# A change to a kernel

A Trainium2 kernel in raw Bass. Each change is traced through the code before it is run; then its result is given, and at the end why.

## The inputs

From the reference program:

~~~python
D_MODEL = 1024
BATCH = 1
SEQ = 1024
DEPTH = 1
DEC_BATCH = 8
DEC_SEQ = 8
PAST_LEN = 2048
PAGE_SIZE = 128
H_ATT = 8
DH_ATT = 64
H_IDX = 8
D_IDX = 64
TOPK_MAX = 256
Q_BLOCK = 128
LRU_W = 512
LRU_BLOCKS = 8
LRU_BS = LRU_W // LRU_BLOCKS
CONV_W = 4
LRU_C = 8.0
H_MEM = 4
DH_MEM = 128
N_MEM = 256
D_FF = 2816
N_BRANCH = 3
EPS = 1e-6
IN_SIZES = (H_ATT * DH_ATT, H_ATT * DH_ATT, H_ATT * DH_ATT, H_IDX * D_IDX, D_IDX, H_IDX,
            LRU_W, LRU_W, H_MEM * DH_MEM, N_BRANCH * D_MODEL)
D_IN = sum(IN_SIZES)
kernel_name = "hybrid_dsa_rglru_memxattn_macaron_step"
~~~

The reference program's inputs, by name, type and shape:

~~~text
x_prompt: float32 [1, 1024, 1024]
x_sample: float32 [8, 8, 1024]
cache_k: float32 [1, 160, 128, 8, 64]
cache_v: float32 [1, 160, 128, 8, 64]
cache_kidx: float32 [1, 160, 128, 64]
page_table: int32 [8, 16]
cache_mem_k: float32 [1, 8, 256, 4, 128]
cache_mem_v: float32 [1, 8, 256, 4, 128]
state_conv: float32 [1, 8, 3, 512]
state_h: float32 [1, 8, 512]
mem_prompt: float32 [1, 256, 1024]
norm_ffn1_g: float32 [1, 1024]
w_ffn1_in: float32 [1, 1024, 5632]
w_ffn1_out: float32 [1, 2816, 1024]
norm_mix_g: float32 [1, 1024]
w_in: float32 [1, 1024, 6728]
q_norm_g: float32 [1, 64]
k_norm_g: float32 [1, 64]
w_attn_o: float32 [1, 512, 1024]
conv_w: float32 [1, 4, 512]
conv_b: float32 [1, 512]
lru_wa: float32 [1, 8, 64, 64]
lru_ba: float32 [1, 512]
lru_wi: float32 [1, 8, 64, 64]
lru_bi: float32 [1, 512]
lru_lambda: float32 [1, 512]
w_lru_o: float32 [1, 512, 1024]
norm_mem_g: float32 [1, 1024]
w_mem_kv: float32 [1, 1024, 1024]
mem_q_norm_g: float32 [1, 128]
mem_k_norm_g: float32 [1, 128]
w_mem_o: float32 [1, 512, 1024]
w_out: float32 [1, 1024, 1024]
norm_ffn2_g: float32 [1, 1024]
w_ffn2_in: float32 [1, 1024, 5632]
w_ffn2_out: float32 [1, 2816, 1024]
~~~

## The kernel

This version passes the check below. Parts that the changes do not touch are left out, as marked.

~~~python
from contextlib import ExitStack, contextmanager
import numpy as np
import concourse.bass as bass
from concourse import mybir
F32 = mybir.dt.float32
F32R = mybir.dt.float32r
BF16 = mybir.dt.bfloat16
I32 = mybir.dt.int32
ALU = mybir.AluOpType
ACT = mybir.ActivationFunctionType
AX = mybir.AxisListType
P = 128
SEQ = 1024
DEC_B = 8
DEC_T = 8
NS = DEC_B * DEC_T
# ... lines 17 to 20 left out
H = 8
DH = 64
HD = H * DH
PAGE = 128
PAGES = 16
PAST = PAGE * PAGES
N_KEYS = PAST + DEC_T
TOPK = 256
H_MEM = 4
N_MEM = 256
# ... lines 31 to 51 left out
    def at(self, name, shape, dt, offset):
        self.n += 1
        return self.nc.alloc_sbuf_tensor_at(f"{name}_{self.n}", shape, dt, offset=offset)
# ... lines 55 to 57 left out
    def sem(name):
        given.append(nc.alloc_semaphore(name=name))
        return given[-1]
# ... lines 61 to 63 left out
AT_H = 16512
AT_W = AT_H + 2 * KT * NT * 4
AT_C = AT_W + 9 * 4096
AT_X = AT_C + 4096
AT_A = AT_X + KT * NT * 4
AT_END = 229344
AT_B = AT_END - 14592
def transposes_pe(pe, nc, jobs, ident, bank, ready, evicted, done):
    for n, job in enumerate(jobs):
        for sem, value in job["needs"]:
# ... lines 74 to 76 left out
        at = 0
        for src in job["src"]:
            rows, cols = src.shape
            mm = pe.transpose(bank[n % len(bank)][0:cols, at:at + rows], src, ident[0:rows, 0:rows])
            at += job.get("step", rows)
        mm.then_inc(done, 1)
def transposes_evict(eng, copy, jobs, which, bank, done, evicted):
    for n, job in enumerate(jobs):
        if n % 2 != which:
            continue
        eng.wait_ge(done, n + 1)
# ... lines 88 to 90 left out
        self.bank, self.x, self.chunks, self.gain, self.ones, self.hi, self.lo = bank, x, chunks, gain, ones, hi, lo
# ... lines 92 to 140 left out
        self.bank, self.x, self.gain, self.ones, self.hi, self.lo = bank, x, gain, ones, hi, lo
# ... lines 142 to 144 left out
        self.after = scratch + 2 * NT * 4
# ... lines 146 to 236 left out
def products(pe, out, w_hi, w_lo, a_hi, a_lo, ks, start, stop, flip=False):
    n = len(ks)
    for i, (kw, ka) in enumerate(ks):
        for j, (w, a) in enumerate(((w_hi, a_hi), (w_hi, a_lo), (w_lo, a_hi))):
            left, right = (a(ka), w(kw)) if flip else (w(kw), a(ka))
            mm = pe.matmul(out, left, right, start=(start and i == 0 and j == 0),
# ... lines 243 to 247 left out
        self.bank, self.norm, self.x, self.h_hi, self.h_lo = bank, norm, x, h_hi, h_lo
# ... lines 249 to 291 left out
    def unit(self, pe, i, u, before=None, after=None):
# ... lines 293 to 387 left out
        bank, sg, up, pr, rs = self.bank, self.sg, self.up, self.pr, self.norm.rs
# ... lines 389 to 440 left out
def decoder_step(nc, I, O):
    ctx = ExitStack()
    with ctx:
        mem = Memory(nc)
        bank_t = ctx.enter_context(nc.psum_tensor("bank", [P, 8, 512], F32))
        bank = [bank_t[:, b, :] for b in range(8)]
        h_hi = mem.at("h_hi", [P, KT, NT], F32R, AT_H)
        h_lo = mem.at("h_lo", [P, KT, NT], F32R, AT_H + KT * NT * 4)
        raw = mem.at("raw", [P, 3, 1024], F32, AT_W)
        w_hi = mem.at("w_hi", [P, 3, 1024], F32R, AT_W + 3 * 4096)
        w_lo = mem.at("w_lo", [P, 3, 1024], F32R, AT_W + 6 * 4096)
        x = mem.at("x", [P, KT, NT], F32, AT_X)
        ident = mem.at("ident", [P, P], F32, AT_C)
        ones = mem.at("ones", [P, P], F32, AT_C + 512)
        ones_half = mem.at("ones_half", [P, P], F32, AT_C + 1024)
        ident16 = mem.at("ident16", [P, P], BF16, AT_C + 1536)
        par = mem.at("par", [P, N_ROWS], F32, AT_C + 1792)
        def column(name, k=0, n=1):
            return par[:, ROWS[name] + k:ROWS[name] + k + n]
        misc = dict(cb=mem.at("cb", [P, P], F32, AT_C + 2208), cb16=mem.at("cb16", [P, P], BF16, AT_C + 2720),
                    t8=mem.at("t8", [P, DEC_T], F32, AT_C + 2976), cb8=mem.at("cb8", [NS, DEC_T], F32, AT_C + 3008),
                    b8=mem.at("b8", [NS, NS], F32, AT_C + 3040),
# ... lines 463 to 469 stand in the diff
        scratch = {name: dram(f"kept_{name}", (n, P, NT)) for name, n in
                   (("q", 4), ("k", 4), ("qm", 4), ("lx", 4), ("lg", 4), ("y", 4), ("g", 24))}
        with phase(nc) as sem:
            norm1 = RootedWhole(sem, mem, bank[6:8], x, column("g_ffn1", 0, KT), ones, h_hi, h_lo, "_ffn1",
                                AT_A + 36864, AT_END - 1024)
            feed1 = Feed(sem, mem, bank, norm1, x, h_hi, h_lo, raw, w_hi, w_lo, I["w_ffn1_in"][0], I["w_ffn1_out"][0],
                         "_ffn1")
            set_sp, set_pool, set_boxes, set_before, set_act, set_dve, set_constants = setup_and_feed(
                nc, sem, mem, bank, feed1, x, ident, ones, ones_half, ident16, par, misc, I)
            norm_mix = NormBehind(sem, mem, [bank[0], bank[1], bank[3]], feed1, x, column("g_mix", 0, KT), ones, h_hi,
                                  h_lo, "_mix", AT_END - 21504)
            mix_sp, mix_pool, mix_pe, mix_act, mix_dve, mix_after_down, mix_next = mixing_inputs(
                nc, sem, mem, bank, feed1, norm_mix, x, x_kept, h_hi, h_lo, raw, w_hi, w_lo, ident, I, O, scratch,
                bias, bias_s, rep, misc, column)
# ... lines 484 to 511 left out
        qT = mem.at("qT", [P, 4, NT], F32, AT_H)
# ... lines 513 to 516 left out
        rq = mem.at("rq", [P, 8, 12], F32, AT_B - 512)
        with phase(nc) as sem:
            keys_and_heads(nc, sem, mem, bank, ident, ones, column, raw, w_hi, w_lo, qT, kT, qmT, mkT, mv, rq, I, O,
                           scratch, mix_next)
        with phase(nc) as sem:
            attention(nc, sem, mem, bank, bank_t, ident, ident16, qT, kT, qmT, mkT, mv, rq, bias, bias_s, rep, I, O)
        with phase(nc) as sem:
# ... lines 524 to 527 left out
            mg_sp, mg_pool, mg_pe, mg_act, mg_dve, mg_before, mg_ring_free = merge(
                nc, sem, mem, bank, feed2, x, raw, w_hi, w_lo, qT, qmT, x_kept, I, scratch)
            res_sp, res_after_down, res_pe, res_act, res_dve = results(nc, sem, mem, bank, feed2, x, ident, O)
# ... lines 531 to 556 left out
def setup_and_feed(nc, sem, mem, bank, feed, x, ident, ones, ones_half, ident16, par, misc, I):
# ... lines 558 to 567 left out
    turned = sem("turned")
    evicted = [sem("evicted_act"), sem("evicted_dve")]
# ... lines 570 to 578 left out
    jobs = [dict(src=[prow[:, :]], dst=par[:, :], psum=lambda b: b[:, 0:N_ROWS],
                 needs=[(made, 3), (rows_loaded, 16 * (len(params) + 4))])]
    for t, (t0, w) in enumerate(TT):
        for half in range(2):
            jobs.append(dict(
                src=[xin[0:w, t, (4 * half + q) * P:(4 * half + q + 1) * P] for q in range(4)],
# ... lines 585 to 591 left out
    def turn(pe, n):
# ... lines 593 to 597 left out
        at = 0
        for src in job["src"]:
            rows, cols = src.shape
            mm = pe.transpose(slot(n)[0:cols, at:at + rows], src, ident[0:rows, 0:rows])
            at += rows
        mm.then_inc(turned, 1)
    def evict(eng, copy, n):
        job = jobs[n]
        eng.wait_ge(turned, n + 1)
        copy(job["dst"], job["psum"](slot(n))).then_inc(evicted[n % 2], 1)
    last_job = (6, 12, 18)
    def on_sp(sp):
        for r, n, src in params:
            sp.dma_start(prow[r:r + n, :], src).then_inc(rows_loaded, 16)
# ... lines 612 to 615 left out
    def on_pool(pool):
        pool.memset(ident[:, :], 0.0).then_inc(cleared, 1)
# ... lines 618 to 620 left out
        for m in (ident, ident16):
            pool.affine_select(out=m[:, :], in_=m[:, :], compare_op=ALU.not_equal, fill=1.0, base=0,
                               pattern=[[-1, P]], channel_multiplier=1).then_inc(made, 1)
    def boxes(pool):
# ... lines 625 to 632 left out
        pool.affine_select(out=b8v, in_=b8v, compare_op=ALU.is_ge, fill=0.0, base=0,
                           pattern=[[-8, DEC_B], [0, DEC_T]], channel_multiplier=1).then_inc(boxed, 1)
        pool.wait_ge(boxed, 1)
        pool.affine_select(out=b8v, in_=b8v, compare_op=ALU.is_ge, fill=0.0, base=7,
                           pattern=[[8, DEC_B], [0, DEC_T]], channel_multiplier=-1).then_inc(boxed, 1)
# ... lines 638 to 676 left out
    def constants(dve):
# ... lines 678 to 683 left out
        for e in range(2):
            dve.tensor_copy(misc["spread"][DH:DH + H, e * NS:(e + 1) * NS].rearrange("p (h t) -> p h t", h=H),
                            ident[DH:DH + H, DH:DH + H].unsqueeze(2).to_broadcast([H, H, DEC_T]))
        for e in range(2):
            rows = slice(e * NS, (e + 1) * NS)
            dve.tensor_reduce(t8[rows, :], ident[rows, rows].rearrange("p (b t) -> p t b", b=DEC_B), AX.X, ALU.add)
# ... lines 690 to 694 left out
def results(nc, sem, mem, bank, feed, x, ident, O):
    rows = mem.at("rows", [P, 9, D], F32, AT_H)
    turned, evicted = sem("y_turned"), sem("y_evicted")
# ... lines 698 to 702 left out
    def turn(pe, m):
# ... lines 704 to 707 left out
        for q in range(4):
            mm = pe.transpose(bank[m % 3][0:w, q * P:(q + 1) * P], x[:, 4 * half + q, t0:t0 + w], ident[:, :])
        mm.then_inc(turned, 1)
    def by_dve(m, eng):
        if m >= 10 and m % 2:
            eng.wait_ge(evicted_dve, (m - 10) // 2 + 1)
        else:
            eng.wait_ge(evicted, m + 1 if m < 10 else 10 + (m - 10) // 2 + 1)
# ... lines 716 to 727 left out
    def evict(eng, copy, m, sem_):
        t, half = divmod(m, 2)
        w = TT[t][1]
        eng.wait_ge(turned, m + 1)
# ... lines 732 to 748 left out
        self.bank, self.feed, self.x, self.gain, self.ones, self.hi, self.lo = bank, feed, x, gain, ones, hi, lo
# ... lines 750 to 826 left out
class Indexer:
    def __init__(self):
# ... lines 829 to 833 left out
        for i in self.order[:-1]:
            keys = (i + 1) * P
            mine = [(i, h, k0, min(512, keys - k0)) for h in range(H) for k0 in range(0, keys, 512)]
# ... lines 837 to 849 left out
def mixing_inputs(nc, sem, mem, bank, feed, norm, x, x_kept, h_hi, h_lo, raw, w_hi, w_lo, ident, I, O, scratch, bias, bias_s, rep, misc, column):
# ... lines 851 to 862 left out
    turn_of = {n: m for m, n in enumerate(staged)}
    at = AT_X
    def place(name, shape, dt, size):
        nonlocal at
        t = mem.at(name, shape, dt, at)
        at += (size + 31) // 32 * 32
        assert at <= AT_B
        return t
    stage = place("stage", [P, 2, 9 * P], F32, 2 * 9 * P * 4)
    S_s = place("S_s", [NS, PAST + DEC_T], F32, (PAST + DEC_T) * 4)
# ... lines 873 to 877 left out
    table = place("table", [1, DEC_B * PAGES], I32, DEC_B * PAGES * 4)
    qi_s = place("qi_s", [P, DEC_B, 2, H, DEC_T], F32, 2 * DEC_B * NS * 4)
# ... lines 880 to 885 left out
    qq = place("qq", [P, H, P], F32R, H * P * 4)
    kw_rows = place("kw_rows", [P, 9, DH + H], F32, 9 * (DH + H) * 4)
# ... lines 888 to 890 left out
    at_late = AT_X + 9216 + (PAST + DEC_T) * 4
# ... lines 892 to 898 left out
    xs = later("xs", [P, DEC_B, 3 + DEC_T], 88 * 4)
# ... lines 900 to 920 left out
    evicted = sem("mix_evicted")
# ... lines 922 to 936 left out
    def dst_of(n):
        kind, j, _ = units[n]
        s = turn_of[n] % 2
# ... lines 940 to 948 left out
    for n in staged:
        s = turn_of[n] % 2
# ... lines 951 to 974 left out
    def on_sp(sp):
        def store(n):
            for dst, src in dst_of(n):
                sp.dma_start(dst, src).then_inc(stored[turn_of[n] % 2], 16)
        for n in range(N + 3):
# ... lines 980 to 1016 left out
            if n - 3 in turn_of:
# ... lines 1018 to 1036 left out
    def on_pool(pool):
        def kidx_pages(job):
# ... lines 1039 to 1041 left out
            for g in range(4):
                at = b * PAGES + 4 * c + g
# ... lines 1044 to 1094 left out
    def on_pe(pe):
        def sample_turn(job):
# ... lines 1097 to 1101 left out
            for g in range(2):
                mm = pe.transpose(bank[7][:, g * P:(g + 1) * P],
                                  kx[:, job % 8, 2 * g:2 * g + 2, :].rearrange("p g d -> p (g d)"), ident[:, :])
            mm.then_inc(kx_turned, 1)
        def sample_dots(job):
            b = job % DEC_B
            pe.wait_ge(kx_copied, job + 1)
            if job == 0:
                pe.wait_ge(qi_placed, 2 * H)
# ... lines 1111 to 1129 left out
        def new_sum():
            pe.wait_ge(srelu, ix.sample_jobs + 1)
            pe.wait_ge(s_evicted, 4)
            for b in range(DEC_B):
                mm = pe.matmul(bank[5][0:NS, 0:DEC_T], wsel[0:NS, b, 0, :], relu_s[0:NS, 0, 8 * b:8 * b + 8],
# ... lines 1135 to 1147 left out
        def turn_v(n):
# ... lines 1149 to 1155 left out
            for g, (a, b) in enumerate(V_TILES):
                for t in range(a, b):
                    t0, w = TT[t]
                    mm = pe.transpose(bank[3 + g][0:w, (t - a) * P:(t - a + 1) * P], vt[:, j % 2, t0:t0 + w],
                                      ident[:, :])
                mm.then_inc(v_turned, 1)
        def turn_states():
            pe.wait_ge(state_in, 16)
            for j in range(LT):
                mm = pe.transpose(bank[7][:, j * 24:(j + 1) * 24], state[:, j * P:(j + 1) * P], ident[0:24, 0:24])
            mm.then_inc(state_turned, 1)
        def turn_tails():
            pe.wait_ge(scanned, LT)
            for j in range(LT):
                mm = pe.transpose(bank[6][0:36, j * P:(j + 1) * P], tail[:, j, :], ident[:, :])
# ... lines 1171 to 1183 left out
        for q, (n, c) in enumerate(order):
# ... lines 1185 to 1202 left out
            if n == EARLY and c == 0:
                pe.wait_ge(evicted, KW_DONE)
                for t, (a, rows) in enumerate(TT):
                    if t % 2 == 0 and t >= 4:
                        pe.wait_ge(kw_copied, t - 2)
                    pe.transpose(bank[3 + t % 4][0:rows, 0:P], kw[:, a:a + rows],
                                 ident[:, :]).then_inc(kw_turned, 1)
                pe.matmul(bank[7][:, 0:NS], misc["spread"][DH:DH + H, :],
                          kw[DH:DH + H, SEQ:NT], start=True, stop=True).then_inc(kw_turned, 1)
# ... lines 1212 to 1233 left out
    def on_act(act):
# ... lines 1235 to 1241 left out
        def v_rows(n):
            j, m = units[n][1], turn_of[n]
# ... lines 1244 to 1253 left out
        def evict(q):
# ... lines 1255 to 1258 left out
            src = bank[q % 3][:, 0:w]
            if kind == "kw":
                act.copy(kw[:, t0:t0 + w], src).then_inc(evicted, 1)
            elif kind == "qi":
                act.copy(qi[:, j, t0:t0 + w], src).then_inc(evicted, 1)
            elif kind == "lx":
                if j >= 1 and c == 0:
                    act.wait_ge(x_used, j)
                if c < 2:
                    act.copy(xp[:, 3 + t0:3 + t0 + w], src).then_inc(evicted, 1)
                else:
                    act.copy(xp[:, 3 + t0:LXT], bank[q % 3][:, 0:SEQ - t0]).then_inc(lx_there, 1)
                    act.copy(xs[:, :, 3:3 + DEC_T], bank[q % 3][:, SEQ - t0:w].rearrange("p (b t) -> p b t", b=DEC_B)
                             ).then_inc(evicted, 1)
            elif kind == "lg":
                if j >= 2 and c == 0:
                    act.wait_ge(y_done, j - 1)
                act.activation(gl[:, j % 2, t0:t0 + w], src, ACT.Gelu_apprx_tanh).then_inc(evicted, 1)
                act.wait_ge(evicted, q + 1)
                act.sem_inc(lg_there, 1)
            elif kind == "v":
                if j == 0 and c == 0:
                    act.wait_ge(summed, len(ix.jobs))
                act.copy(vt[:, j % 2, t0:t0 + w], src).then_inc(evicted, 1)
            else:
                m = turn_of[n]
# ... lines 1285 to 1287 left out
                if kind == "g":
                    act.activation(dst, src, ACT.Sigmoid).then_inc(evicted, 1)
                else:
                    act.copy(dst, src).then_inc(evicted, 1)
# ... lines 1292 to 1330 left out
        for q, (n, c) in enumerate(order):
# ... lines 1332 to 1339 left out
            if n == EARLY and c == 0:
                for t, (a, rows) in enumerate(TT):
                    act.wait_ge(kw_turned, t + 1)
                    act.copy(kw_rows[0:rows, t, :], bank[3 + t % 4][0:rows, 0:DH + H]).then_inc(kw_copied, 1)
# ... lines 1344 to 1356 left out
            if 0 <= s - 2 <= ix.sample_jobs and (s - 2) % DEC_B == DEC_B - 1 or s - 2 == ix.sample_jobs:
# ... lines 1358 to 1364 left out
                else:
                    act.copy(S_s[:, PAST:PAST + DEC_T], bank[5][0:NS, 0:DEC_T]).then_inc(s_evicted, 1)
# ... lines 1367 to 1394 left out
    def on_dve(dve):
        steps = [0]
        def after(ins):
            ins.then_inc(sel, 1)
# ... lines 1399 to 1402 left out
        scale = H ** -0.5 * DH ** -0.5
# ... lines 1404 to 1406 left out
        dve.tensor_scalar(kw_rows[:, 0:8, DH:DH + H], kw_rows[:, 0:8, DH:DH + H], scale, None,
# ... lines 1408 to 1433 left out
        for h in range(H):
            for half in range(2):
                rows = slice(half * DH, (half + 1) * DH)
                at_h = h % 2 * DH
                src = qi[at_h:at_h + DH, h // 2, SEQ:NT]
                dve.tensor_copy(qi_s[half * DH:(half + 1) * DH, :, half, h, :],
                                src.rearrange("p (b t) -> p b t", b=DEC_B)).then_inc(qi_placed, 1)
        n = [0]
        def then(ins):
            n[0] += 1
            ins.then_inc(step, 1)
# ... lines 1445 to 1468 left out
        def convolve(j):
# ... lines 1470 to 1477 left out
            for k in range(4):
                w = column("conv_w", 4 * k + j)
                src = ((conv[:, 0:SEQ], xp[:, k:k + SEQ]), (cs, xs[:, :, k:k + DEC_T]))
                for part, (dst, x_) in enumerate(src):
                    if k == 0:
                        ins = dve.tensor_scalar(dst, x_, w, column("conv_b", j), ALU.mult, ALU.add)
                    else:
                        ins = dve.scalar_tensor_tensor(dst, x_, w, dst, ALU.mult, ALU.add)
                    if k == 3 and part == 1:
                        ins.then_inc(conv_done, 1)
                    elif part == 0:
                        n[0] += 1
                        ins.then_inc(step, 1)
                    else:
                        then(ins)
            dve.tensor_copy(tail[:, j, 0:3], xp[:, SEQ:LXT])
            dve.tensor_copy(tail[:, j, 3:27].rearrange("p (b s) -> p b s", b=DEC_B),
                            xs[:, :, DEC_T:DEC_T + 3]).then_inc(x_used, 1)
# ... lines 1496 to 1499 left out
        def scan(j):
# ... lines 1501 to 1511 left out
            dve.tensor_copy(tail[:, j, 28:36], hh[:, SEQ:NT].rearrange("p (b t) -> p b t", b=DEC_B)[
                :, :, DEC_T - 1]).then_inc(scanned, 1)
# ... lines 1514 to 1519 left out
        def add_head(i, m):
# ... lines 1521 to 1524 left out
            if h == 0:
                ins = dve.tensor_scalar(dst, relu[:, m % 4, 0:w], weight, None, ALU.mult)
            else:
                dve.wait_ge(summed, m - (ix.of_block[i][-1] + 1 - ix.of_block[i][0]) // H + 1)
                ins = dve.scalar_tensor_tensor(dst, relu[:, m % 4, 0:w], weight, dst, ALU.mult, ALU.add)
            ins.then_inc(summed, 1)
# ... lines 1531 to 1536 left out
        def sample_bar():
            dve.wait_ge(s_evicted, 5)
            new = S_s[:, PAST:PAST + DEC_T]
# ... lines 1540 to 1546 left out
        for at_p, p in enumerate(ix.order):
            scores = S_s[:, :] if p == "S" else S[:, (p + 1) % 2, 0:(p + 1) * P]
            rows = NS if p == "S" else P
            following = add_jobs(ix.order[at_p + 1]) if at_p + 1 < len(ix.order) else []
            rounds = TOPK // 8
            for r_ in range(rounds):
                if steps[0]:
                    dve.wait_ge(sel, steps[0])
                after(dve.max(top8[0:rows, :], scores))
                dve.wait_ge(sel, steps[0])
                after(dve.match_replace(scores, top8[0:rows, :], scores, TAKEN))
                for f, args in between.get((p, r_), []):
                    f(*args)
                for f, args in following[len(following) * r_ // rounds:len(following) * (r_ + 1) // rounds]:
                    f(*args)
# ... lines 1562 to 1569 stand in the diff
        if n in (12, 21):
            norm.pe_sum(pe, (n - 12) // 9)
    return on_sp, on_pool, on_pe, on_act, on_dve, after_down, (N + 2) % 3
def keys_and_heads(nc, sem, mem, bank, ident, ones, column, raw, w_hi, w_lo, qT, kT, qmT, mkT, mv, rq, I, O, scratch, first_slot):
    tiles = [("k", j) for j in range(4)] + [("q", j) for j in range(4)] + [("qm", j) for j in range(4)]
    N, M = len(tiles), 8
    KR, QR = 8, 12
    at = AT_X + 8192
    def place(name, shape, dt, size):
        nonlocal at
        t = mem.at(name, shape, dt, at)
        at += (size + 31) // 32 * 32
        assert at <= AT_B - 512
        return t
    sq = place("hsq", [P, 2, NT], F32, 2 * NT * 4)
# ... lines 1585 to 1603 left out
    home = {"k": kT, "q": qT, "qm": qmT}
# ... lines 1605 to 1627 left out
    with nc.Block() as block:
# ... lines 1629 to 1688 left out
        def _(pe):
            def w(which, u):
                return lambda k: which[:, slot(u), k * P:(k + 1) * P]
            def keys(u):
# ... lines 1693 to 1727 left out
            def turn_keys(j):
                pe.wait_ge(k_normed, 3 * (j + 1))
                for g, (a, b) in enumerate(V_TILES):
                    if 3 * j + g >= 2:
                        pe.wait_ge(k_evicted, 3 * j + g - 1)
                    for t in range(a, b):
                        t0, w_ = TT[t]
                        mm = pe.transpose(bank[6 + (3 * j + g) % 2][0:w_, (t - a) * P:(t - a + 1) * P],
                                          kT[:, j, t0:t0 + w_], ident[:, :])
                    mm.then_inc(k_turned, 1)
            pe.wait_ge(m_scaled, 2)
            for g in range(4):
                for k in range(2):
                    for t in range(2):
                        at_ = (2 * g + k) * P
                        mm = pe.transpose(bank[3 + g][:, (2 * k + t) * P:(2 * k + t + 1) * P],
                                          m_n[:, t, at_:at_ + P], ident[:, :])
                mm.then_inc(m_turned, 1)
            pe.wait_ge(m_low, KT)
            keys(0)
# ... lines 1748 to 1750 left out
            for u in range(1, 4):
                keys(u)
# ... lines 1753 to 1776 left out
            for t, (t0, w_) in enumerate(TT[0:8]):
                mm = pe.transpose(bank[3][0:w_, t * QR:(t + 1) * QR], qs[:, t0:t0 + w_], ident[0:QR, 0:QR])
# ... lines 1779 to 1784 left out
            for t in range(2):
                for h in range(4):
                    mm = pe.transpose(bank[t][:, h * P:(h + 1) * P], mkT[:, h, t * P:(t + 1) * P], ident[:, :])
# ... lines 1788 to 1790 left out
        def _(act):
# ... lines 1792 to 1806 left out
            def copy_values(p):
                a, b = (0, 1) if slot(4 + 2 * p) < slot(5 + 2 * p) else (1, 0)
                for t in range(2):
                    act.wait_ge(ready, 4 + 2 * p + t + 1)
                    v = mv[:, t, 2 * p * P:(2 * p + 2) * P].rearrange("p (a c) -> p a c", a=2)
                    src = bank[6 + t][:, 0:2 * P].rearrange("p (a c) -> p a c", a=2)
                    if a == 0:
                        act.copy(v, src).then_inc(copied, 1)
                    else:
                        act.copy(v[:, 1, :], src[:, 0, :])
                        act.copy(v[:, 0, :], src[:, 1, :]).then_inc(copied, 1)
# ... lines 1818 to 1888 left out
        def _(dve):
# ... lines 1890 to 1910 left out
            dve.tensor_copy(spread_k[:, :, :].rearrange("r n (e p) -> r (n e) p", e=2),
                            ident[0:KR, 0:KR].unsqueeze(2).to_broadcast([KR, KR, DH])).then_inc(spreads, 1)
# ... lines 1913 to 1917 left out
            dve.tensor_copy(spread_q[:, 0:4, :].rearrange("r n (e p) -> r (n e) p", e=2),
                            ident[0:QR, 0:8].unsqueeze(2).to_broadcast([QR, 8, DH]))
            dve.tensor_copy(spread_q[:, 4:8, :],
                            ident[0:QR, 8:12].unsqueeze(2).to_broadcast([QR, 4, P])).then_inc(spreads, 1)
# ... lines 1922 to 1945 left out
                t = home[kind][:, j, SEQ:NT]
                dve.scalar_tensor_tensor(t, t, gains[:, 0:1] if kind == "q" else gains[:, 1:2],
                                         bank[4][:, n * NS:(n + 1) * NS], ALU.mult, ALU.mult).then_inc(q_normed, 1)
def par_columns(cols, j):
    return cols.rearrange("p (b k) -> p b k", k=LT)[:, :, j]
def attention_plan():
    jobs = []
    for i in (0, 7, 1, 6, 2, 5, 3, 4):
        jobs += [("att", i, h) for h in range(H)] + [("mem", i, h) for h in range(H_MEM)]
    slots = [
        [("kt", 0), ("kt", 1), ("kt", 2), ("kt", 3)],
        [("sc", 0), ("kt", 4), ("kt", 5), ("kt", 6), ("kt", 7)],
        [("sc", 1), ("kt", 8), ("kt", 9), ("kt", 10), ("kt", 11)],
        [("sc", 2), ("kt", 12), ("kt", 13), ("kt", 14), ("kt", 15)],
# ... lines 1960 to 1966 stand in the diff
        [],
    ]
    plan = []
    turns = 0
    def add(*entry):
        nonlocal turns
        turn = None
        if entry[0] in ("turn", "oturn", "kt", "pt", "mpt", "ot", "mot"):
            turn = turns
            turns += 1
        plan.append((entry, turn))
    n = len(jobs)
    for s in range(n + 2):
        if s < n:
            add("scores", s)
        if 0 <= s - 2:
            add("values", s - 2)
            kind, i, h = jobs[s - 2]
            if (kind, h) in (("att", H - 1), ("mem", H_MEM - 1)):
# ... lines 1986 to 1996 left out
def attention(nc, sem, mem, bank, bank_t, ident, ident16, qT, kT, qmT, mkT, mv, rq, bias, bias_s, rep, I, O):
    jobs, plan = attention_plan()
    at = AT_X + 8192
    def place(name, shape, dt, size):
        nonlocal at
        t = mem.at(name, shape, dt, at)
        at += (size + 31) // 32 * 32
        assert at <= AT_B - 512, (name, at - AT_B)
        return t
    KR, UP = 6, PAGES + 2
    kt4 = mem.at("kt4", [P, 2, 4, 512], F32, AT_H + 12 * NT * 4)
    v_ring = mem.at("v_ring", [P, UP, 512], F32, AT_W)
    vp = place("vp", [P, 8, 512], F32, 16384)
    k_ring = place("k_ring", [P, KR, 512], F32, KR * 2048)
# ... lines 2011 to 2019 stand in the diff
    om_ = place("om", [32, 512], F32, 2048)
    vn = place("vn", [DEC_T, 512], F32, 2048)
    mks = place("mks", [P, 4, N_MEM], F32, 4096)
    pm = place("pm", [32, N_MEM], F32, 1024)
    ptm = place("ptm", [P, 2, 32], F32, 256)
    stats = place("stats", [P, 16], F32, 64)
    nm, rsum, rinv, top = stats[:, 0:4], stats[:, 4:8], stats[:, 8:12], stats[:, 12:16]
    st = mem.at("st", [P, 8], F32, AT_C + 3552)
    table = mem.at("table2", [1, DEC_B * PAGES], I32, AT_C + 3584)
    turn_bank = [bank[4], bank[7]]
    table_in, vp_in = sem("table_in"), sem("vp_in")
    k_in = [sem(f"k_in{i}") for i in range(KR)]
    v_in = [sem(f"v_in{i}") for i in range(3)]
    vn_in = sem("vn_in")
    built0, built = sem("qbd_zero"), sem("qbd_built")
    scored, topped, maxed = sem("scored"), sem("topped"), sem("maxed")
    exped, inverted = sem("exped"), sem("inverted")
    valued, normed = sem("valued"), sem("normed")
# ... lines 2038 to 2044 stand in the diff
    use_of = {}
    for entry, _ in plan:
        if entry[0] in ("sc", "msc", "pv", "mpv"):
            use_of[entry] = len(use_of)
    def root(s):
        what, i, h = jobs[s]
        at_h = h if what == "att" else H + h
        return rq[:, i, at_h:at_h + 1]
    def wait_turn(eng, turn):
        eng.wait_ge(evicted[turn % 2], turn // 2 + 1)
    def last_turn(s):
        blocks = jobs[s][1] + 1 if jobs[s][0] == "att" else 2
        g = (blocks - 1) // 4 * 4
        return turn_of[("turn", s, g, blocks - g)]
    def turns_of(s):
        blocks = jobs[s][1] + 1 if jobs[s][0] == "att" else 2
        return [turn_of[("turn", s, g, min(4, blocks - g))] for g in range(0, blocks, 4)]
    def evict(eng, copy, me, entry, turn):
        if turn is None or turn % 2 != me:
            return
        b = turn_bank[me]
        eng.wait_ge(turned, turn + 1)
        kind = entry[0]
        if kind == "turn":
            _, s, g, w = entry
            if s >= 1:
                eng.wait_ge(valued, s)
            copy(pt[:, g:g + w, :], b[:, 0:w * P].rearrange("p (g n) -> p g n", n=P)).then_inc(evicted[me], 1)
        elif kind == "oturn":
            s = entry[1]
            dst = qT if jobs[s][0] == "att" else qmT
            i = jobs[s][1]
            copy(dst[:, :, i * P:(i + 1) * P], b.rearrange("p (g n) -> p g n", g=4)).then_inc(evicted[me], 1)
        elif kind == "kt":
            _, b_, u = entry
            if u < PAGES:
                g = u // 4
                if 4 * b_ + g >= 2:
                    older = (b_, g - 2) if g >= 2 else (b_ - 1, g + 2)
                    eng.wait_ge(used5, use_of[("sc", *older)] + 1)
                dst = kt4[:, g % 2, :, (u % 4) * P:(u % 4 + 1) * P]
            else:
                if b_ >= 1:
                    eng.wait_ge(used5, use_of[("msc", b_ - 1)] + 1)
                dst = mks[:, :, (u - PAGES) * P:(u - PAGES + 1) * P]
            copy(dst, b.rearrange("p (g n) -> p g n", g=4)).then_inc(evicted[me], 1)
        elif kind == "pt":
# ... lines 2092 to 2101 stand in the diff
            copy(ptm[:, :, :], b[:, 0:64].rearrange("p (g n) -> p g n", g=2)).then_inc(evicted[me], 1)
        elif kind == "ot":
# ... lines 2104 to 2112 stand in the diff
            src = b[:, 0:160].rearrange("p (j c) -> p j c", c=40)[:, :, 0:DEC_T]
            copy(qmT[:, :, SEQ + 8 * b_:SEQ + 8 * b_ + 8], src).then_inc(evicted[me], 1)
    with nc.Block() as block:
        @block.sync
        def _(sp):
            sp.dma_start(table[:, :], I["page_table"].rearrange("b g -> (b g)").rearrange(
                "(a n) -> a n", a=1)).then_inc(table_in, 16)
            sp.dma_start(vp[:, :, :], O["new_v_prompt"][0, 0].rearrange("(t p) h d -> p t (h d)", p=P)
                         ).then_inc(vp_in, 16)
            sp.wait_ge(table_in, 16)
            for b in range(DEC_B):
                pages = {}
                def page(u):
                    if u not in pages:
                        at = b * PAGES + u
                        pages[u] = sp.value_load(table[0:1, at:at + 1], min_val=0, max_val=I["cache_k"].shape[1] - 1)
                    return pages[u]
                def source(name, mem_name, u):
                    if u < PAGES:
                        return I[name][0][bass.ds(page(u), 1)].rearrange("a p h d -> p (a h d)")
                    return I[mem_name][0][b].rearrange("(t p) h d -> t p (h d)", p=P)[u - PAGES]
                for u in range(UP):
                    n = b * UP + u
                    if n >= KR:
                        before = divmod(n - KR, UP)
                        sp.wait_ge(turned, turn_of[("kt", *before)] + 1)
                    sp.dma_start(k_ring[:, n % KR, :], source("cache_k", "cache_mem_k", u)).then_inc(k_in[n % KR], 16)
                    if u == 0 and b >= 1:
                        sp.wait_ge(used5, use_of[("pv", b - 1)] + 1)
                        sp.wait_ge(used5, use_of[("mpv", b - 1)] + 1)
                    sp.dma_start(v_ring[:, u, :], source("cache_v", "cache_mem_v", u)).then_inc(v_in[u // 8], 16)
                    if u == 0:
                        sp.dma_start(vn[:, :], O["new_v_sample"][0][b].rearrange("t h d -> t (h d)")
# ... lines 2146 to 2152 stand in the diff
                for e in range(2):
                    h = 2 * j + e
# ... lines 2155 to 2161 stand in the diff
                pool.tensor_copy(qmbd[:, :, h, h * 8:h * 8 + 8],
                                 qmT[:, h, SEQ:NT].rearrange("p (b t) -> p b t", b=DEC_B)).then_inc(built, 1)
        @block.tensor
        def _(pe):
            for entry, turn in plan:
                kind, s = entry[0], entry[1]
                if turn is not None and turn >= 2:
                    wait_turn(pe, turn - 2)
                tb = turn_bank[turn % 2] if turn is not None else None
                if kind == "scores":
                    what, i, h = jobs[s]
                    b0 = 2 * (s % 2)
                    if s >= 2:
                        pe.wait_ge(exped, s - 1)
# ... lines 2176 to 2178 left out
                    else:
                        r = slice((h % 2) * DH, (h % 2) * DH + DH)
                        keys = (i + 1) * P
                        for c, k0 in enumerate(range(0, keys, 512)):
                            w = min(512, keys - k0)
# ... lines 2184 to 2186 left out
                            mm = pe.matmul(out, qT[r, h // 2, i * P:(i + 1) * P], kT[r, h // 2, k0:k0 + w],
                                           start=False, stop=True)
                    mm.then_inc(scored, 1)
                elif kind == "turn":
                    _, s, g, w = entry
                    pe.wait_ge(exped, s + 1)
                    for q in range(w):
                        mm = pe.transpose(tb[:, q * P:(q + 1) * P], pb[:, s % 2, (g + q) * P:(g + q + 1) * P],
                                          ident[:, :])
                    mm.then_inc(turned, 1)
                elif kind == "values":
# ... lines 2198 to 2204 left out
                    if what == "att":
                        for j in range(i + 1):
                            mm = pe.matmul(bank[6][:, h * DH:(h + 1) * DH], pt[:, j, :],
                                           vp[:, j, h * DH:(h + 1) * DH], start=(j == 0), stop=(j == i))
                    else:
                        for j in range(2):
                            mm = pe.matmul(bank[6][:, h * P:(h + 1) * P], pt[:, j, :], mv[:, j, h * P:(h + 1) * P],
                                           start=(j == 0), stop=(j == 1))
                    mm.then_inc(valued, 1)
                elif kind == "oturn":
                    pe.wait_ge(normed, s + 1)
                    for j in range(4):
                        mm = pe.transpose(tb[:, j * P:(j + 1) * P], o_sb[:, j * P:(j + 1) * P], ident[:, :])
                    mm.then_inc(turned, 1)
                elif kind == "kt":
                    n = s * UP + entry[2]
                    pe.wait_ge(k_in[n % KR], 16 * (n // KR + 1))
                    for j in range(4):
                        mm = pe.transpose(tb[:, j * P:(j + 1) * P], k_ring[:, n % KR, j * P:(j + 1) * P], ident[:, :])
                    mm.then_inc(turned, 1)
                elif kind == "sc":
                    _, b, g = entry
                    if use_of[entry]:
                        pe.wait_ge(freed5, use_of[entry])
                    if b == 0 and g == 0:
                        pe.wait_ge(built, 12)
                    w = 512 if g < 4 else DEC_T
                    if g < 4:
# ... lines 2233 to 2245 stand in the diff
                    pe.wait_ge(freed5, use_of[entry])
                    for u in (PAGES, PAGES + 1):
                        wait_turn(pe, turn_of[("kt", s, u)])
                    for h in range(H_MEM):
                        mm = pe.matmul(bank[5][0:32, 0:N_MEM], qmbd[:, s, h, :], mks[:, h, :], start=(h == 0),
# ... lines 2251 to 2279 stand in the diff
                elif kind == "ot":
                    pe.wait_ge(s_norm, s + 1)
                    pe.transpose(tb[:, 0:P], os_[:, :], ident[:, :]).then_inc(turned, 1)
                elif kind == "mpt":
                    pe.wait_ge(m_exp, s + 1)
                    for j in range(2):
                        mm = pe.transpose(tb[:, j * 32:(j + 1) * 32], pm[:, j * P:(j + 1) * P], ident[0:32, 0:32])
                    mm.then_inc(turned, 1)
                elif kind == "mpv":
                    pe.wait_ge(freed5, use_of[entry])
                    wait_turn(pe, turn_of[("mpt", s)])
                    pe.wait_ge(v_in[2], 32 * (s + 1))
                    for j in range(2):
                        mm = pe.matmul(bank[5][0:32, :], ptm[:, j, :], v_ring[:, PAGES + j, :], start=(j == 0),
                                       stop=(j == 1))
                    mm.then_inc(used5, 1)
                elif kind == "mot":
                    pe.wait_ge(m_norm, s + 1)
                    for j in range(4):
                        mm = pe.transpose(tb[:, j * 32:(j + 1) * 32], om_[:, j * P:(j + 1) * P], ident[0:32, 0:32])
                    mm.then_inc(turned, 1)
        @block.scalar
        def _(act):
            for entry, turn in plan:
                kind, s = entry[0], entry[1]
                evict(act, act.copy, 0, entry, turn)
                if kind == "exp":
                    what, i, h = jobs[s]
                    b0 = 2 * (s % 2)
                    keys = (i + 1) * P if what == "att" else N_MEM
                    act.wait_ge(maxed, s + 1)
                    if s >= 2:
                        act.wait_ge(turned, last_turn(s - 2) + 1)
                    if s >= 4:
                        act.wait_ge(inverted, s - 3)
                    act.activation(pb[:, s % 2, 0:keys], bank_t[:, b0:b0 + 2, :].rearrange("p b n -> p (b n)")[:, 0:keys],
                                   ACT.Exp, bias=nm[:, s % 4:s % 4 + 1], scale=root(s),
                                   accum_out=rsum[:, s % 4:s % 4 + 1]).then_inc(exped, 1)
                elif kind == "sc":
                    _, b, g = entry
# ... lines 2320 to 2326 stand in the diff
                    act.activation(ps[:, :], ps[:, :], ACT.Exp, bias=st[:, 0:1], accum_out=st[:, 1:2]).then_inc(s_exp, 1)
                elif kind == "msc":
                    act.wait_ge(m_max, s + 1)
                    if s >= 1:
                        act.wait_ge(turned, turn_of[("mpt", s - 1)] + 1)
                    act.activation(pm[:, :], bank[5][0:32, 0:N_MEM], ACT.Exp, bias=st[0:32, 3:4],
                                   accum_out=st[0:32, 4:5]).then_inc(m_exp, 1)
                    act.wait_ge(m_exp, s + 1)
# ... lines 2335 to 2343 stand in the diff
                if kind == "scores":
                    what, i, h = jobs[s]
                    b0 = 2 * (s % 2)
                    keys = (i + 1) * P if what == "att" else N_MEM
                    dve.wait_ge(scored, s + 1)
                    if s >= 4:
                        dve.wait_ge(exped, s - 3)
                    dve.tensor_reduce(top[:, s % 4:s % 4 + 1], bank_t[:, b0:b0 + 2, :].rearrange(
                        "p b n -> p (b n)")[:, 0:keys], AX.X, ALU.max, negate=True).then_inc(topped, 1)
                    dve.wait_ge(topped, s + 1)
                    dve.tensor_tensor(nm[:, s % 4:s % 4 + 1], top[:, s % 4:s % 4 + 1], root(s),
                                      ALU.mult).then_inc(maxed, 1)
                elif kind == "values":
                    what, i, h = jobs[s]
# ... lines 2358 to 2362 left out
                    if h == 0 and s >= 1:
                        dve.wait_ge(turned, turn_of[("oturn", s - 1)] + 1)
                    dve.tensor_scalar(o_sb[:, h * w:(h + 1) * w], bank[6][:, h * w:(h + 1) * w],
                                      rinv[:, s % 4:s % 4 + 1], None, ALU.mult).then_inc(normed, 1)
                elif kind == "soft":
# ... lines 2368 to 2370 left out
                    dve.tensor_reduce(st[:, 0:1], ps[:, :], AX.X, ALU.max, negate=True).then_inc(s_max, 1)
                elif kind == "scale":
# ... lines 2373 to 2375 left out
                    dve.tensor_scalar(ps[:, :], ps[:, :], st[:, 2:3], None, ALU.mult).then_inc(s_scaled, 1)
# ... lines 2377 to 2380 left out
                elif kind == "pv":
                    dve.wait_ge(used5, use_of[entry] + 1)
                    if s >= 1:
                        dve.wait_ge(turned, turn_of[("ot", s - 1)] + 1)
# ... lines 2385 to 2387 left out
                elif kind == "mpv":
# ... lines 2389 to 2392 left out
                    if s >= 1:
                        dve.wait_ge(turned, turn_of[("mot", s - 1)] + 1)
# ... lines 2395 to 2397 left out
def merge(nc, sem, mem, bank, feed, x, raw, w_hi, w_lo, qT, qmT, x_kept, I, scratch):
# ... lines 2399 to 2408 left out
    branches = [("w_attn_o", qT), ("w_mem_o", qmT), ("w_lru_o", oy)]
# ... lines 2410 to 2602 left out
OUTS = [("y_prompt", (1, SEQ, D)), ("y_sample", (DEC_B, DEC_T, D)), ("new_k_prompt", (1, 1, SEQ, H, DH)),
        ("new_v_prompt", (1, 1, SEQ, H, DH)), ("new_kidx_prompt", (1, 1, SEQ, DH)),
        ("new_mem_k_prompt", (1, 1, N_MEM, H_MEM, P)), ("new_mem_v_prompt", (1, 1, N_MEM, H_MEM, P)),
        ("new_conv_prompt", (1, 1, 3, LRU_W)), ("new_h_prompt", (1, 1, LRU_W)),
        ("new_k_sample", (1, DEC_B, DEC_T, H, DH)), ("new_v_sample", (1, DEC_B, DEC_T, H, DH)),
        ("new_kidx_sample", (1, DEC_B, DEC_T, DH)), ("new_conv_sample", (1, DEC_B, 3, LRU_W)),
# ... lines 2609 to 2620 left out
~~~

## The check

Each version is built for the chip and then run in the instruction-level simulator with its race detector on. The run must end, and the outputs must be finite and agree with the reference within bounds. A version can fail by a data race, a semaphore race, a deadlock, NaN or inf, wrong values, a read of memory that it has not written, or a refusal by the build. The simulator fills memory that was never written with NaN and refuses most reads of bytes that still belong to an earlier tile.

## Change 1, to the kernel above

~~~diff
--- before.py
+++ after.py
@@ -463,7 +463,7 @@
                     spread=mem.at("spread", [P, 2 * NS], F32, AT_C + 3296))
         bias = mem.at("bias", [P, 36 * P], BF16, AT_B)
         bias_s = mem.at("bias_s", [NS, PAST + DEC_T], BF16, AT_B + 9216)
-        rep = mem.at("rep", [NS, DEC_B, NS], BF16, AT_B + 9216 + 4128)
+        rep = mem.at("rep", [NS, DEC_B * NS + 16], BF16, AT_B + 9216 + 4128)
         def dram(name, shape):
             return nc.dram_tensor(name, shape, F32, kind="Internal").ap()
         x_kept = dram("x_kept", (P, KT, NT))
@@ -1562,8 +1562,9 @@
             dve.wait_ge(sel, steps[0])
             dst = bias_s[:, :] if p == "S" else bias[:, bias_at(p):bias_at(p + 1)]
             after(dve.tensor_scalar(dst, scores, BARRED * 1.25, BIG, ALU.is_gt, ALU.mult))
+        dve.memset(rep[:, DEC_B * NS:DEC_B * NS + 16], 0.0)
         for b in range(DEC_B):
-            dve.tensor_scalar(rep[:, b, :].rearrange("p (h t) -> p h t", h=H),
+            dve.tensor_scalar(rep[:, b * NS:(b + 1) * NS].rearrange("p (h t) -> p h t", h=H),
                               t8[0:NS, :].unsqueeze(1).to_broadcast([NS, H, DEC_T]), b8[:, 8 * b:8 * b + 1], None,
                               ALU.mult)
     def after_down(pe, n):
@@ -1960,7 +1961,7 @@
         [("sc", 3), ("sc", 4)],
         [("soft",), ("kt", 16), ("kt", 17)],
         [("scale",), ("msc",)],
-        [("pt", 0), ("pt", 1), ("pt", 2)],
+        [("pt", 0), ("pt", 1), ("pt", 2), ("pt", 3), ("pt", 4)],
         [("pv",), ("mpt",)],
         [("mpv",), ("ot",)],
         [("mot",)],
@@ -2011,9 +2012,9 @@
     pb = place("pb", [P, 2, SEQ], F32, 8192)
     pt = place("pt", [P, 8, P], F32, 4096)
     ps = place("ps", [P, PAST + DEC_T], F32, (PAST + DEC_T) * 4)
-    own = place("own", [P, NS], F32, NS * 4)
-    pts = place("pts", [P, PAGES + 1, NS], F32, (PAGES + 1) * NS * 4)
-    qbd = place("qbd", [P, DEC_B, 4, NS], F32, 8192)
+    pts = place("pts", [P, (PAGES + 1) * NS + 16], F32, ((PAGES + 1) * NS + 16) * 4)
+    qbd = place("qbd", [P, DEC_B * 4 * NS + 16], F32, 8192 + 64)
+    qbd4 = qbd[:, 0:DEC_B * 4 * NS].rearrange("p (b j n) -> p b j n", b=DEC_B, j=4)
     qmbd = place("qmbd", [P, DEC_B, 4, 32], F32, 4096)
     o_sb = place("o_sb", [P, 512], F32, 2048)
     os_ = place("os", [P, P], F32, P * 4)
@@ -2038,7 +2039,7 @@
     turned = sem("turned2")
     evicted = [sem("turn_act"), sem("turn_dve")]
     used5, freed5 = sem("used5"), sem("freed5")
-    s_scaled, own_made = sem("s_scaled"), sem("own_made")
+    s_scaled, tail_clear = sem("s_scaled"), sem("tail_clear")
     s_max, s_exp, s_inv, s_norm = sem("s_max"), sem("s_exp"), sem("s_inv"), sem("s_norm")
     m_max, m_exp, m_inv, m_norm = sem("m_max"), sem("m_exp"), sem("m_inv"), sem("m_norm")
     turn_of = {entry: turn for entry, turn in plan if turn is not None}
@@ -2092,10 +2093,12 @@
             _, b_, g = entry
             if b_ >= 1:
                 eng.wait_ge(used5, use_of[("pv", b_ - 1)] + 1)
-            if g < 2:
-                copy(pts[:, 8 * g:8 * g + 8, :], b.rearrange("p (g n) -> p g n", n=NS)).then_inc(evicted[me], 1)
+            if g < 4:
+                copy(pts[:, 4 * g * NS:(4 * g + 4) * NS].rearrange("p (g j c) -> p g j c", g=4, j=4),
+                     b.rearrange("p (g j c) -> p g j c", g=4, j=4)[:, :, :, 0:16]).then_inc(evicted[me], 1)
             else:
-                copy(pts[0:DEC_T, PAGES, :], b[0:DEC_T, 0:NS]).then_inc(evicted[me], 1)
+                copy(pts[0:DEC_T, PAGES * NS:(PAGES + 1) * NS].rearrange("p (j c) -> p j c", j=4),
+                     b[0:DEC_T, 0:P].rearrange("p (j c) -> p j c", j=4)[:, :, 0:16]).then_inc(evicted[me], 1)
         elif kind == "mpt":
             if entry[1] >= 1:
                 eng.wait_ge(used5, use_of[("mpv", entry[1] - 1)] + 1)
@@ -2104,9 +2107,8 @@
             b_ = entry[1]
             for e in range(2):
                 r, at = slice(e * DH, (e + 1) * DH), SEQ + 8 * b_
-                src = b[r, 0:96].rearrange("p (j c) -> p j c", c=32)[:, :, 8 * e:8 * e + DEC_T]
-                copy(qT[r, 0:3, at:at + 8], src)
-                ins = copy(qT[r, 3, at:at + 8], b[r, 112 + 8 * e:120 + 8 * e])
+                src = b[r, 0:P].rearrange("p (j c) -> p j c", c=32)[:, :, 8 * e:8 * e + DEC_T]
+                ins = copy(qT[r, :, at:at + 8], src)
             ins.then_inc(evicted[me], 1)
         elif kind == "mot":
             b_ = entry[1]
@@ -2146,7 +2148,7 @@
                                      ).then_inc(vn_in, 16)
         @block.gpsimd
         def _(pool):
-            pool.memset(qbd[:, :, :, :], 0.0).then_inc(built0, 1)
+            pool.memset(qbd[:, :], 0.0).then_inc(built0, 1)
             pool.memset(qmbd[:, :, :, :], 0.0).then_inc(built0, 1)
             pool.wait_ge(built0, 2)
             for j in range(4):
@@ -2155,7 +2157,7 @@
                     r = slice(e * DH, (e + 1) * DH)
                     if h:
                         pool.wait_ge(built, h)
-                    pool.tensor_copy(qbd[r, :, j, h * 8:h * 8 + 8],
+                    pool.tensor_copy(qbd4[r, :, j, h * 8:h * 8 + 8],
                                      qT[r, j, SEQ:NT].rearrange("p (b t) -> p b t", b=DEC_B)).then_inc(built, 1)
             pool.wait_ge(built, H)
             for h in range(H_MEM):
@@ -2233,13 +2235,13 @@
                         for u in range(4 * g, 4 * g + 4):
                             wait_turn(pe, turn_of[("kt", b, u)])
                     for j in range(4):
-                        a = min(16 * j, 32)
-                        pe.matmul(bank[5][32 * j:32 * j + 32, 0:w], rep[:, b, a:a + 32],
+                        a = b * NS + 16 * j
+                        pe.matmul(bank[5][32 * j:32 * j + 32, 0:w], rep[:, a:a + 32],
                                   bias_s[:, g * 512:g * 512 + w], start=True, stop=False, tile_position=(0, 32 * j))
                     for j in range(4):
-                        a = min(16 * j, 32)
+                        a = (4 * b + j) * NS + 16 * j
                         keys = kt4[:, g % 2, j, :] if g < 4 else kT[:, j, SEQ + 8 * b:SEQ + 8 * b + 8]
-                        mm = pe.matmul(bank[5][32 * j:32 * j + 32, 0:w], qbd[:, b, j, a:a + 32], keys, start=False,
+                        mm = pe.matmul(bank[5][32 * j:32 * j + 32, 0:w], qbd[:, a:a + 32], keys, start=False,
                                        stop=True, tile_position=(0, 32 * j))
                     mm.then_inc(used5, 1)
                 elif kind == "msc":
@@ -2251,29 +2253,29 @@
                                        stop=(h == 3))
                     mm.then_inc(used5, 1)
                 elif kind == "pt":
-                    pe.wait_ge(own_made, 1)
                     pe.wait_ge(s_scaled, s + 1)
                     g = entry[2]
-                    if g < 2:
-                        for q in range(8):
-                            k = 8 * g + q
-                            mm = pe.matmul(tb[:, q * NS:(q + 1) * NS], ps[:, k * P:(k + 1) * P], own[:, :],
-                                           start=True, stop=True)
+                    if g < 4:
+                        for q in range(4):
+                            k = 4 * g + q
+                            mm = pe.transpose(tb[:, q * P:(q + 1) * P], ps[:, k * P:(k + 1) * P], ident[:, :])
                     else:
-                        mm = pe.matmul(tb[0:DEC_T, 0:NS], ps[:, PAST:PAST + DEC_T], own[:, :], start=True, stop=True)
+                        mm = pe.transpose(tb[0:DEC_T, 0:P], ps[:, PAST:PAST + DEC_T], ident[:, :])
                     mm.then_inc(turned, 1)
                 elif kind == "pv":
                     pe.wait_ge(freed5, use_of[entry])
-                    for g in range(3):
+                    for g in range(5):
                         wait_turn(pe, turn_of[("pt", s, g)])
+                    if s == 0:
+                        pe.wait_ge(tail_clear, 1)
                     pe.wait_ge(v_in[0], 128 * (s + 1))
                     pe.wait_ge(v_in[1], 128 * (s + 1))
                     pe.wait_ge(vn_in, 16 * (s + 1))
                     for k in range(PAGES + 1):
                         for j in range(4):
-                            a = min(16 * j, 32)
-                            left, right = (pts[:, k, a:a + 32], v_ring[:, k, j * P:(j + 1) * P]) if k < PAGES else \
-                                (pts[0:DEC_T, k, a:a + 32], vn[:, j * P:(j + 1) * P])
+                            a = k * NS + 16 * j
+                            left, right = (pts[:, a:a + 32], v_ring[:, k, j * P:(j + 1) * P]) if k < PAGES else \
+                                (pts[0:DEC_T, a:a + 32], vn[:, j * P:(j + 1) * P])
                             mm = pe.matmul(bank[5][32 * j:32 * j + 32, 0:P], left, right, start=(k == 0),
                                            stop=(k == PAGES), tile_position=(0, 32 * j))
                     mm.then_inc(used5, 1)
@@ -2320,7 +2322,7 @@
                     w = 512 if g < 4 else DEC_T
                     act.wait_ge(used5, use_of[entry] + 1)
                     if b >= 1:
-                        act.wait_ge(turned, turn_of[("pt", b - 1, 2)] + 1)
+                        act.wait_ge(turned, turn_of[("pt", b - 1, 4)] + 1)
                     act.copy(ps[:, g * 512:g * 512 + w], bank[5][:, 0:w]).then_inc(freed5, 1)
                 elif kind == "soft":
                     act.wait_ge(s_max, s + 1)
@@ -2335,9 +2337,7 @@
                     act.sem_inc(freed5, 1)
         @block.vector
         def _(dve):
-            dve.tensor_copy(own[:, 0:48].rearrange("p (j c) -> p j c", c=16),
-                            ident[:, 0:96].rearrange("p (j c) -> p j c", c=32)[:, :, 0:16])
-            dve.tensor_copy(own[:, 48:NS], ident[:, 112:P]).then_inc(own_made, 1)
+            dve.memset(pts[:, (PAGES + 1) * NS:(PAGES + 1) * NS + 16], 0.0).then_inc(tail_clear, 1)
             for entry, turn in plan:
                 kind, s = entry[0], entry[1]
                 evict(dve, dve.tensor_copy, 1, entry, turn)
~~~

### Trace

1. The diff, hunk by hunk.
 - `rep`: from [64, 8, 64] to flat [64, 528] bf16, at AT_B + 13344.
 - End of `on_dve` in `mixing_inputs`: a memset of `rep[:, 512:528]`; each write becomes `rep[:, b * NS:(b + 1) * NS]`.
 - Plan slot: three `pt` turns become five.
 - `own` goes; `pts` becomes flat [128, 1104] fp32; `qbd` becomes flat [128, 2064], with the view `qbd4`.
 - Semaphore `own_made` is replaced by `tail_clear`.
 - `evict` of `pt`: `g < 4` writes 256 columns of `pts`, g = 4 writes partitions 0:8 only.
 - `evict` of `ot`: one copy per `e` instead of two.
 - GpSimd: memset over the flat `qbd`; the copies go through `qbd4`.
 - PE `sc`: windows `a = b * NS + 16 * j` and `a = (4 * b + j) * NS + 16 * j`, 32 columns wide, into bank 5.
 - PE `pt`: transposes into bank 4 or 7. PE `pv`: five turn waits, a `tail_clear` wait, window `a = k * NS + 16 * j`.
 - ACT `sc`: waits for turn ("pt", b-1, 4).
 - DVE prologue: the `own` copies go, a memset of `pts[:, 1088:1104]` comes.

2. Space. `rep` takes 528 * 2 = 1056 bytes, so it ends at AT_B + 14400, against AT_END = AT_B + 14592. In the placed area, `own` 256 + `pts` 4352 + `qbd` 8192 = 12800 bytes become 4416 + 8256 = 12672, both multiples of 32. The total shrinks by 128, so `assert at <= AT_B - 512` still holds.

3. Do `rep` reads stay on written bytes? Window b = 0, j = 0 is 0:32; b = 3, j = 2 is 224:256; b = 7, j = 3 is 496:528. Columns 0:512 are written by the loop over b and 512:528 by the memset, all on partitions 0:64. Writers and readers are in different `phase` blocks, and the memset and the loop write disjoint columns on VectorE. Every byte read has a writer.

4. `qbd` windows: b = 0, j = 0 is 0:32; b = 0, j = 3 is 240:272, running 16 columns into block b = 1, j = 0; b = 7, j = 3 is 31*64 + 48 = 2032 to 2064, the exact end. `pool.memset(qbd[:, :], 0.0)` covers all of it on 128 partitions, and `pe.wait_ge(built, 12)` comes after the copies, which themselves wait `built0` at 2. The spilled rows 112:128 of bank 5 hold another sample's query against these keys, or zeros for b = 7: finite numbers. The wanted j = 3 rows move from 112:128 to 96:112.

5. Does the `pt` turn match? `ps[:, k*P:(k+1)*P]` is [128, 128], transposed against `ident[:, :]`, four to a 512-column bank. The copy takes `[:, :, :, 0:16]` of groups of 32, so `pts[:, 64k + 16j + c]` comes from row 32j + c. For j = 3 that is rows 96:112, consistent with step 4. For g = 4, the input [128, 8] gives an output of 8 partitions by 128, read by `b[0:DEC_T, 0:P]`. The source shape is [128, 4, 4, 16], equal to the destination. PSUM reads go to ACT and VectorE, which have PSUM access.

6. Can five turns hang? PE waits turn - 2 before each; turn parity selects ACT or VectorE; each engine walks the same plan. For b = 0 the `pt` eviction has no `used5` wait; for b >= 1 it waits for `pv` b-1, which lies earlier in the plan. The `pt` turn waits `s_scaled`, incremented at the earlier `scale` entry. No backward wait appears. ACT overwriting `ps` waits for turn 4, the last reader; the Trainium skill's TensorE page says matmuls complete in program order, so this count covers turns 0 to 3.

7. Waits removed with `own`: `own_made` guarded only `own`. `tail_clear` reaches 1 from the memset, and PE waits for it at s = 0. That closes columns 1088:1104.

8. Now the `pv` windows over `pts`, for b = 0. Is each byte written first?
 - k = 0, j = 0: columns 0:32, all 128 partitions, from the g = 0 copy.
 - k = 0, j = 3: 48:80, reaching page 1; the g = 0 copy writes 0:256.
 - k = 3, j = 3: 240:272, reaching g = 1's part, awaited by `for g in range(5)`.
 - k = 15, j = 2: 992:1024, last columns of g = 3.
 - k = 15, j = 3: a = 960 + 48 = 1008, so 1008:1040. Since k < PAGES, `left` is `pts[:, a:a + 32]`, all 128 partitions.
 - k = 16, j = 3: 1072:1104 on partitions 0:8, covered by g = 4 and the tail.

9. Who writes columns 1024:1040 on partitions 8:128? The g < 4 copies end at column 1024. The g = 4 copy writes `pts[0:DEC_T, PAGES * NS:(PAGES + 1) * NS]`, partitions 0:8. The VectorE memset writes 1088:1104. The two printed GpSimd memsets cover `qbd` and `qmbd` only. Nobody writes them, in any sample. The old window `min(16 * j, 32)` stopped at 64 within page k, so its full-height reads never touched page 16.

10. Consequence: the first `pv`, at k = 15, j = 3, loads 120 partitions by 16 columns of bytes that `pts` never received. They either hold an earlier phase's tile, since `pts` sits in reused space, or are NaN fill. The product would land in unused rows 112:128 of bank 5, but the read itself is refused.

11. Remaining place: `ot` reads `b[r, 0:P]` in groups of 32, columns 8e:8e+8, giving [64, 4, 8] into `qT[r, :, at:at + 8]`. This fits the new row layout.

12. Weighing: space, plan and semaphores hold. The uncovered read is certain on every schedule, from sample 0 on. NaN or stale data in rows 112:128 could only follow it. The forecast is a refused read of memory that this tile never wrote.

Verdict before the run: it reads memory that it has not written, or goes out of bounds (chance of passing: 4 in 100).

### Result

The version read memory that it had not written, or went out of bounds.

~~~text
RuntimeError: Attempt to read data for sbuf tensor pts_106_13245 (id: 111) accessed memory that's potentially conflicting with
  - m_hi_94_12494 (line 54, 
~~~

## Trying a fix

Steps 9 and 10 found it: the message's refused read of `pts_106_13245` fits `pts[:, 1008:1040]`, whose columns 1024:1040 lack a writer on partitions 8:128. The conflicting `m_hi_94_12494` is an earlier tile; its entry, with line 54, is cut. Page 16 needs clearing before its eviction.

~~~diff
--- before.py
+++ after.py
@@ -2254,4 +2254,5 @@
                     mm.then_inc(used5, 1)
                 elif kind == "pt":
+                    pe.wait_ge(tail_clear, 1)
                     pe.wait_ge(s_scaled, s + 1)
                     g = entry[2]
@@ -2267,6 +2268,4 @@
                     for g in range(5):
                         wait_turn(pe, turn_of[("pt", s, g)])
-                    if s == 0:
-                        pe.wait_ge(tail_clear, 1)
                     pe.wait_ge(v_in[0], 128 * (s + 1))
                     pe.wait_ge(v_in[1], 128 * (s + 1))
@@ -2338,5 +2337,5 @@
         @block.vector
         def _(dve):
-            dve.memset(pts[:, (PAGES + 1) * NS:(PAGES + 1) * NS + 16], 0.0).then_inc(tail_clear, 1)
+            dve.memset(pts[:, PAGES * NS:(PAGES + 1) * NS + 16], 0.0).then_inc(tail_clear, 1)
             for entry, turn in plan:
                 kind, s = entry[0], entry[1]
~~~

The memset now writes columns 1024:1104 on all partitions, so the k = 15, j = 3 window is fully written. It overlaps the g = 4 eviction on partitions 0:8. Moving the `tail_clear` wait ahead of the `pt` transposes orders that eviction after the memset through `turned`, on either engine, and still covers `pv`. No space or count changes. The remaining risk is a second fault in the left-out lines or the new turn parity. Chance of passing: 88 in 100.

The patched version passed the check.

The run confirms that the refused read is gone and no second fault shows; the patched version was not run on a chip. The patch cures the fault: the bytes are written, and the moved `tail_clear` wait orders the overlapping g = 4 eviction after the memset. It gives up no part of the change. A wait in that eviction branch would also do. The moved wait was not tested alone, so its need is not proven.

## Why change 1 failed

The deciding rule is the check's: most reads of bytes that still belong to an earlier tile are refused, this matmul's read among them. Being placed over those bytes does not make them part of `pts`; only a write does. Before the change, `min(16 * j, 32)` kept each window inside its own page, and page 16 was read only on partitions 0:8, where it was written.

On a chip the stale values reach only rows 112:128 of bank 5, which the `ot` copy drops. If they are finite, likely only the checker objects; not run, and the eviction into `os_` is left out.

The trace in hindsight. Steps 8 and 9 decided it, and both hold. Of the two possibilities in step 10, an earlier tile's bytes or NaN fill, the message settles the first. Step 6 rested partly on left-out plan lines, since the code that places the slots is not printed in full; the patched version keeps the five turns and passes, so no deadlock showed there. The trace named no second fault, and the run showed none.

To carry over. When per-block windows on a padded tile become flat windows that overrun into the next block, check the last full-height block against a neighbour written on fewer partitions, not just the padding after the end.
